# A change to a kernel

A Trainium2 kernel in raw Bass. Each change is traced through the code before it is run; then its result is given, and at the end why.

## The inputs

From the reference program:

~~~python
D_MODEL = 1024
BATCH = 1
SEQ = 512
DEPTH = 1
DEC_BATCH = 8
DEC_SEQ = 8
PAST_LEN = 4096
PAGE_SIZE = 128
HEAD_DIM = 64
N_HEADS_FOX = 8
N_HEADS_DIL = 8
DIL_PATTERNS = ((128, 1), (512, 4), (2048, 16))
N_GROUPS = len(DIL_PATTERNS)
D_FOX = N_HEADS_FOX * HEAD_DIM
D_DIL = N_HEADS_DIL * HEAD_DIM
D_FF = 4 * D_MODEL
ROPE_THETA = 10000.0
EPS = 1e-6
Q_BLOCK = 128
FORGET_BIAS_MIN = 2.0
FORGET_BIAS_MAX = 9.0
D_IN = 3 * D_FOX + N_HEADS_FOX + N_GROUPS * 3 * D_DIL + 2 * D_MODEL
kernel_name = "fox_dilated_gated_hybrid_step"
_drawn_inputs = setup_inputs
def setup_inputs(seed: int = 0) -> dict:
    key = jax.random.key(seed)
    ks = iter(jax.random.split(key, 32))
    nrm = lambda shape, scale=1.0: scale * jax.random.normal(next(ks), shape, jnp.float32)
    n_pages = PAST_LEN // PAGE_SIZE
    n_phys = -(-5 * DEC_BATCH * n_pages // 4)
    head_bias = jnp.linspace(FORGET_BIAS_MIN, FORGET_BIAS_MAX, N_HEADS_FOX, dtype=jnp.float32)
    inp = {}
    inp['x_prompt'] = nrm((BATCH, SEQ, D_MODEL))
    inp['x_sample'] = nrm((DEC_BATCH, DEC_SEQ, D_MODEL))
    inp['cache_fox_k'] = nrm((DEPTH, n_phys, PAGE_SIZE, N_HEADS_FOX, HEAD_DIM))
    inp['cache_fox_v'] = nrm((DEPTH, n_phys, PAGE_SIZE, N_HEADS_FOX, HEAD_DIM))
    inp['cache_fox_logf'] = jax.nn.log_sigmoid(head_bias + nrm((DEPTH, n_phys, PAGE_SIZE, N_HEADS_FOX), 0.5))
    for g, (w, _r) in enumerate(DIL_PATTERNS):
        inp['cache_win%d_kv' % (g + 1)] = nrm((DEPTH, DEC_BATCH, min(w, PAST_LEN), 2, N_HEADS_DIL, HEAD_DIM))
    inp['page_table'] = jax.random.permutation(next(ks), n_phys)[: DEC_BATCH * n_pages].reshape(
        DEC_BATCH, n_pages).astype(jnp.int32)
    inp['norm1_g'] = 1.0 + nrm((DEPTH, D_MODEL), 0.05)
    inp['w_in'] = nrm((DEPTH, D_MODEL, D_IN), D_MODEL ** -0.5)
    inp['b_forget'] = head_bias + nrm((DEPTH, N_HEADS_FOX), 0.1)
    inp['qn_fox_g'] = 1.0 + nrm((DEPTH, HEAD_DIM), 0.05)
    inp['kn_fox_g'] = 1.0 + nrm((DEPTH, HEAD_DIM), 0.05)
    inp['qn_dil_g'] = 1.0 + nrm((DEPTH, N_GROUPS, HEAD_DIM), 0.05)
    inp['kn_dil_g'] = 1.0 + nrm((DEPTH, N_GROUPS, HEAD_DIM), 0.05)
    inp['w_branch_a'] = nrm((DEPTH, D_FOX, D_MODEL), D_FOX ** -0.5)
    inp['w_branch_b'] = nrm((DEPTH, D_DIL, D_MODEL), D_DIL ** -0.5)
    inp['w_out'] = nrm((DEPTH, D_MODEL, D_MODEL), D_MODEL ** -0.5)
    inp['norm2_g'] = 1.0 + nrm((DEPTH, D_MODEL), 0.05)
    inp['w_up'] = nrm((DEPTH, D_MODEL, D_FF), D_MODEL ** -0.5)
    inp['w_down'] = nrm((DEPTH, D_FF, D_MODEL), D_FF ** -0.5)
    return inp
def setup_inputs(seed=0):
    import zlib
    import numpy as np
    out = dict(_drawn_inputs(seed))
    spreads = {}
    factors = {'qn_fox_g': 8.0, 'qn_dil_g': 8.0}
    for name, (base, spread) in spreads.items():
        noise = np.random.default_rng([zlib.crc32(name.encode()), seed]).standard_normal(out[name].shape)
        drawn = base * np.exp(spread * noise) if base else spread * noise
        out[name] = __import__('jax').numpy.asarray(drawn.astype(out[name].dtype))
    for name, factor in factors.items():
        out[name] = (out[name] * factor).astype(out[name].dtype)
    return out
~~~

## The kernel

This version passes the check below. Parts that the changes do not touch are left out, as marked.

~~~python
from contextlib import ExitStack
import numpy as np
import concourse.bass as bass
from concourse import mybir
F32 = mybir.dt.float32
F32R = mybir.dt.float32r
I32 = mybir.dt.int32
ALU = mybir.AluOpType
ACT = mybir.ActivationFunctionType
AX = mybir.AxisListType
P = 128
D_MODEL = 1024
SEQ = 512
DEC_BATCH = 8
DEC_SEQ = 8
# ... lines 16 to 18 left out
HEADS = 8
HEAD_DIM = 64
D_HEADS = HEADS * HEAD_DIM
PAIRS = HEADS // 2
DIL = ((128, 1), (512, 4), (2048, 16))
SETS = 1 + len(DIL)
# ... lines 25 to 28 left out
KT = D_MODEL // P
N_SAMPLE = DEC_BATCH * DEC_SEQ
N_TOK = SEQ + N_SAMPLE
# ... lines 32 to 35 left out
Q_TILES = SEQ // P
# ... lines 37 to 48 left out
RESIDUES = DIL[1][1]
NATURAL_SETS = 2
# ... lines 51 to 61 left out
def project_tokens(nc, a, sem, ident, qk_raw, k_raw, pages, early_in):
    with ExitStack() as ctx:
        def sb(name, shape, dt=F32):
            return ctx.enter_context(nc.sbuf_tensor(name, shape, dt))
# ... lines 66 to 150 left out
        def slab_source(n):
            if n < N_SLABS:
                s, j = n // 6, n % 6
                col = s * 3 * D_HEADS + (HEADS if s else 0) + (j // 2) * D_HEADS
                rows = w_in[(j % 2) * 512:(j % 2) * 512 + 512, col:col + D_HEADS]
# ... lines 156 to 171 left out
        def _(sp):
# ... lines 173 to 222 left out
            def copy_windows(b):
                for g in (0, 1):
                    keep = DIL[g][0] - DEC_SEQ
# ... lines 226 to 458 left out
        def _(ve):
# ... lines 460 to 542 left out
            with ve.Fori(0, SETS) as s:
                for c in range(2):
                    scale = (float(HEAD_DIM) ** -0.5, 1.0)[c]
# ... lines 546 to 587 left out
        def _(pe):
# ... lines 589 to 650 left out
            def half_chunk(s, c, half):
                slot = half
                first = s == 0 and c == 0 and half == 0
# ... lines 654 to 705 left out
FOX, WIN = 0, 1
# ... lines 707 to 711 left out
WIN_NEW = len(DIL) * DEC_SEQ
# ... lines 713 to 717 left out
NEW_VALUES_AT = (9, 11)
# ... lines 719 to 757 left out
        for behind, stage in stages:
# ... lines 759 to 770 left out
def straight(runs, length, *stages):
    for n in range(runs * length + max(behind for behind, _ in stages)):
        for behind, stage in stages:
            at, i = divmod(n - behind, length)
            if 0 <= at < runs:
                stage(at, i)
# ... lines 777 to 780 left out
def raw_part(of_keys, s):
    return 2 * of_keys + (s < NATURAL_SETS)
# ... lines 783 to 789 left out
def load_group(nc, sp, a, what, raw, slots, pages, held_pages, b, i):
# ... lines 791 to 804 left out
    rows = a["windows"][w][0, bass.ds(b, 1)].rearrange("a (m r) k h d -> m (a r) k (h d)", r=DIL[w][1])
    sp.dma_start(raw[:, i % RAW_RING, 0:tiles, :], rows[:, at:at + tiles, 0 if what == "K" else 1, :]).then_inc(slots[i % RAW_RING], 16)
def attend_sample(nc, a, sem, ident, o_t, qk_raw, ahead, k_raw, pages, early_in):
    with ExitStack() as ctx:
        def sb(name, shape, dt=F32):
            return ctx.enter_context(nc.sbuf_tensor(name, shape, dt))
# ... lines 811 to 852 left out
        o_ps = ps("o_ps", [P, 512])
# ... lines 854 to 937 left out
        def _(gp):
# ... lines 939 to 941 left out
            def lay_queries(kind, b):
                sets = slice(0, 1) if kind == FOX else slice(1, SETS)
                view = q_st[:, sets, :].rearrange("p s (q n) -> p s q n", n=144)
                for hh in range(2):
                    rows = slice(64 * hh, 64 * hh + 64)
# ... lines 947 to 965 left out
            def values_lo(b, i):
                slot, tiles = i % VV_RING, group_tiles(i)
                if isinstance(b, int) and b == 0 and i == 0:
                    gp.wait_ge(vs_stored, 16 * 2 * SETS)
                if not late_values(b, i):
                    done(gp, v_hi, group_index(b, i))
                    gp.tensor_tensor(vv_lo[:, slot, 0:tiles, :], v_raw[:, i % RAW_RING, 0:tiles, :], vv_hi[:, slot, 0:tiles, :].bitcast(F32),
                                     ALU.subtract).then_inc(v_lo, 1)
                if i in NEW_VALUES_AT:
                    done(gp, v_summed, group_index(b, LAST) - PER_BATCH)
                    gp.wait_ge(new_zeroed, 3)
                    hold(gp)
                    kind, first, count = ((FOX, 0, DEC_SEQ), (WIN, DEC_SEQ, WIN_NEW))[NEW_VALUES_AT.index(i)]
                    rows = a["vn_s"][b].rearrange("c r d -> r c d").bitcast(F32R)
                    gp.dma_start(vn[0:count, :, kind, :], rows[first:first + count]).then_inc(vn_in, 16)
# ... lines 981 to 989 left out
            gp.tensor_tensor(kn_lo[:], kn_raw, kn_hi[:].bitcast(F32), ALU.subtract).then_inc(parts_lo, 1)
# ... lines 991 to 994 left out
            def first_pair(j):
                def stage(b, i):
                    if b == DEC_BATCH - 1 and i == LAST:
                        piece_lo(gp, ahead, 0, j)
# ... lines 999 to 1001 left out
        def _(act):
# ... lines 1003 to 1005 left out
            for dst, src in ((qn_hi, qn_raw), (kn_hi, kn_raw)):
                act.activation(dst[:], src, ACT.Copy).then_inc(parts_hi, 1)
            def load_bias(b, i):
# ... lines 1009 to 1013 left out
                rows = a["sfx_s"][bass.ds(b, 1), :, :, cols].rearrange("a h c n -> (a h c) n").unsqueeze(1)
# ... lines 1015 to 1020 left out
            def out_low(b, i):
# ... lines 1022 to 1029 left out
                act.activation(o_low[:], o_ps[HT:2 * HT, :], ACT.Copy, scale=r_den[HT:2 * HT, kind:kind + 1]).then_inc(o_low_done, 1)
            def exponentials(b, i):
# ... lines 1032 to 1037 left out
            def keys_hi(b, i):
                if isinstance(b, int) and b == 0 and i == 6:
                    act.wait_ge(sample_v_in, 16)
                    act.activation(vs_hi, vs_raw, ACT.Copy).then_inc(vs_hi_done, 1)
# ... lines 1042 to 1049 left out
                act.activation(kt_hi[:, slot, :, 0:n], ktp[:, i % 2, :, 0:n], ACT.Copy).then_inc(k_hi, 1)
            def values_hi(b, i):
                slot, tiles = i % VV_RING, group_tiles(i)
                if isinstance(b, int) and b == 0 and i == 0:
                    act.wait_ge(vs_stored, 16 * 2 * SETS)
                arrived(act, v_in, b, i)
                done(act, v_summed, group_index(b, i) - VV_RING)
                act.activation(vv_hi[:, slot, 0:tiles, :], v_raw[:, i % RAW_RING, 0:tiles, :], ACT.Copy).then_inc(v_hi, 1)
            def first_pair(j):
                def stage(b, i):
                    if b < DEC_BATCH - 1 or i < LAST:
                        return
                    if j == 0:
                        done(act, s_done, group_index(b, LAST))
                    piece_hi(act, ahead, j)
# ... lines 1065 to 1068 left out
        def _(ve):
# ... lines 1070 to 1073 left out
            ve.tensor_tensor(qn_lo[:], qn_raw, qn_hi[:].bitcast(F32), ALU.subtract).then_inc(parts_lo, 1)
            def keys_lo(b, i):
                slot, n = i % KT_RING, group_tiles(i) * P
                done(ve, k_hi, group_index(b, i))
                ve.tensor_tensor(kt_lo[:, slot, :, 0:n], ktp[:, i % 2, :, 0:n], kt_hi[:, slot, :, 0:n].bitcast(F32),
                                 ALU.subtract).then_inc(k_lo, 1)
# ... lines 1080 to 1110 left out
            def scores_sum(b, i):
# ... lines 1112 to 1122 left out
                for at, lo, hi, part in lots:
                    last = ve.tensor_tensor_reduce(out=scores[kind][:, at:at + hi - lo], in0=s_ps[0:HT, i % S_RING, lo:hi], in1=s_tmp[:, i % 2, lo:hi],
                                                   scale=1.0, scalar=-3.0e38, op0=ALU.add, op1=ALU.max, accum_out=mx_parts[:, part:part + 1])
                last.then_inc(s_done, 1)
            def probs_lo(b, i):
# ... lines 1128 to 1132 left out
                ve.tensor_tensor(pt[:, slot, 0:tiles, 1, :], pt_ps[:, 0:tiles * HT].rearrange("p (i n) -> p i n", n=HT),
                                 pt[:, slot, 0:tiles, 0, :].bitcast(F32), ALU.subtract).then_inc(p_lo, 1)
            def values_lo(b, i):
                if not late_values(b, i):
                    return
                slot, tiles = i % VV_RING, group_tiles(i)
                done(ve, v_hi, group_index(b, i))
                ve.tensor_tensor(vv_lo[:, slot, 0:tiles, :], v_raw[:, i % RAW_RING, 0:tiles, :], vv_hi[:, slot, 0:tiles, :].bitcast(F32),
                                 ALU.subtract).then_inc(v_lo_late, 1)
# ... lines 1142 to 1150 left out
            def denominator(b, i):
# ... lines 1152 to 1157 left out
                for rows in (slice(0, HT), slice(HT, 2 * HT)):
                    ve.reciprocal(r_den[rows, kind:kind + 1], den[:, kind:kind + 1]).then_inc(r_den_done, 1)
# ... lines 1160 to 1172 left out
            def out_diagonal(b, i):
# ... lines 1174 to 1178 left out
                for hh in range(2):
                    rows = slice(64 * hh, 64 * hh + 64)
# ... lines 1181 to 1190 left out
        def _(pe):
            for s in (k_turned, k_scored, p_turned, v_summed):
                pe.sem_inc(s, PER_BATCH)
            def turn_probs(b, i):
# ... lines 1195 to 1205 left out
                if group_last(i):
                    n, rows = tiles * P, new_rows(i)
# ... lines 1208 to 1256 left out
SPREAD, NEAR, FAR = 0, 1, 2
FOX_TILES = Q_TILES * (Q_TILES + 1) // 2
GROUPS = ((SPREAD, (0, 1)), (SPREAD, (2, 3)), (NEAR, (2, 3)), (NEAR, (0, 1)), (FAR, (3,)), (FAR, (2,)), (FAR, (0, 1)))
STEPS = len(GROUPS)
S_BANKS, T_BANKS, STATS = 3, 2, 3
FIRST_SLOT = (0, 2 * Q_TILES, 4 * Q_TILES - 1)
P_SLOTS = FIRST_SLOT[FAR] + FOX_TILES + 3
SPREAD_JOBS, NEAR_JOBS, FAR_JOBS = ((0,), (1,), (2, 3)), ((0, 2), (1, 3)), ((0, 1), (2, 3))
SPREAD_BEHIND, NEAR_BEHIND, FAR_BEHIND = (6, 7, 9), (10, 11), (12, 13)
KEEP_BEHIND, EXP_P_BEHIND, TURN_BEHIND, LOW_BEHIND = 1, 2, 4, 5
PART_ORDER = (2, 3, 1, 0)
PIECES = ((0, 2), (0, 3), (None, 2), (None, 3), (0, 1), (None, 1), (0, 0), (None, 0), (1, 2), (1, 3), (1, 1), (1, 0))
PIECE_STEP = (0, 0, 1, 1, 2, 4, 5, 7, 3, 4, 5, 7)
# ... lines 1270 to 1275 left out
PIECES_BEHIND, FIRST_PIECES_BEHIND = 8, 16
# ... lines 1277 to 1282 left out
HI_OF = {None: "k_hi", 0: "q_hi", 1: "upper_hi"}
def raw_cols(ahead, hh, s):
    rows = slice(0, P) if hh is None else slice(64 * hh, 64 * hh + 64)
    return ahead["raw"][rows, 1 if hh is None else 0, s * SEQ:(s + 1) * SEQ]
def part_of(ahead, p, part, hh, s):
    return ahead["k"][p % 2][:, part, s] if hh is None else ahead["q"][64 * hh:64 * hh + 64, part, hh, s]
def clear_part(ve, ahead, n):
    hh, sets = n // 2, slice(0, NATURAL_SETS) if n % 2 else slice(NATURAL_SETS, SETS)
    ve.memset(ahead["q"][64 - 64 * hh:128 - 64 * hh, :, hh, sets].bitcast(F32), 0.0).then_inc(ahead["zeroed"], 1)
def piece_hi(act, ahead, j):
    hh, s = PIECES[j]
    act.wait_ge(ahead["raw_in"][raw_part(hh is None, s)], 16)
    act.activation(part_of(ahead, 0, 0, hh, s), raw_cols(ahead, hh, s), ACT.Copy).then_inc(ahead[HI_OF[hh]], 1)
def piece_lo(eng, ahead, p, j):
    hh, s = PIECES[j]
    eng.wait_ge(ahead[HI_OF[hh]], sum(h == hh for h, _ in PIECES) * p + sum(h == hh for h, _ in PIECES[:j + 1]))
    done = ahead["upper_lo" if hh == 1 else "part_lo"]
    eng.tensor_tensor(part_of(ahead, p, 1, hh, s), raw_cols(ahead, hh, s), part_of(ahead, p, 0, hh, s).bitcast(F32), ALU.subtract).then_inc(done, 1)
def unit_tiles(kind, n):
    if kind == SPREAD:
# ... lines 1303 to 1307 left out
def unit_cols(i, n):
    kind, units = GROUPS[i]
    first = sum(len(unit_tiles(kind, m)) for m in units if units.index(m) < units.index(n)) * P
    return slice(first, first + len(unit_tiles(kind, n)) * P)
# ... lines 1312 to 1314 left out
def early_prompt(nc, raw_at, qk_raw):
# ... lines 1316 to 1322 left out
    ahead = dict(raw=qk_raw, share_last=at("share_last3", [P, 3, SEQ], F32, offset=tail_at),
                 spread_last=at("spread_last3", [P, SEQ], F32, offset=tail_at + 4 * 3 * SEQ),
                 rows_last=at("rows_last3", [P, P], F32, offset=tail_at + 4 * 4 * SEQ), q=at("q_parts3", [P, 2, 2, SETS, SEQ], F32R, offset=q_at),
                 k=[at(f"k_parts3{n}", [P, 2, SETS, SEQ], F32R, offset=(k_at, small_at + SMALL_ROOM)[n]) for n in range(2)],
                 masks=at("masks3", [P, 4 * P], F32, offset=small_at),
                 bias=at("bias3", [P, 2, FOX_TILES * P], F32, offset=small_at + 4 * (4 * P)))
    for name in ("q_hi", "k_hi", "part_lo", "upper_hi", "upper_lo", "zeroed", "masks_in", "shares_sent", "share_in"):
        ahead[name] = nc.alloc_semaphore(f"ahead_{name}")
    for name, count in (("raw_in", 4), ("bias_in", 2)):
        ahead[name] = [nc.alloc_semaphore(f"ahead_{name}{n}") for n in range(count)]
    return ahead
def by_residue(x):
    return x.rearrange("p (m r) -> p r m", r=RESIDUES)
def by_part(x):
    return x.rearrange("p (r m) -> p r m", r=RESIDUES)
# ... lines 1338 to 1340 left out
def attend_prompt(nc, a, sem, ident, o_t, ahead, o_all, w_raw, slab_loaded, lead):
    with ExitStack() as ctx:
        def sb(name, shape, dt=F32):
            return ctx.enter_context(nc.sbuf_tensor(name, shape, dt))
        def ps(name, shape):
            return ctx.enter_context(nc.psum_tensor(name, shape, F32))
        base = nc.sbuf_base
        share = sb("share3", [P, 3, SEQ])
        o_spread = sb("o_spread3", [P, 2, SEQ])
        stat = sb("stat3", [P, STATS, 3, 2, Q_TILES])
# ... lines 1351 to 1357 stand in the diff
        sb("query_room3", [P, 2, 2, SETS, SEQ])
        v_hi = sb("v_hi3", [P, V_RING, Q_TILES, P], F32R)
        v_lo = sb("v_lo3", [P, V_RING, Q_TILES, P], F32R)
        sb("key_room3", [P, (GAP + SMALL_ROOM) // 4 + 2 * 2 * SETS * SEQ])
        v_raw = w_raw[:, 1].rearrange("p (s t n) -> p s t n", s=SETS, t=Q_TILES)
        probs = sb("probs3", [P, sum(group_cols(i) for i in range(STEPS))])
        pt_hi = sb("pt_hi3", [P, P_SLOTS, P], F32R)
        pt_lo = sb("pt_lo3", [P, P_SLOTS, P], F32R)
        q, k, masks, bias = (ahead[n] for n in ("q", "k", "masks", "bias"))
        raw_in, q_hi, k_hi, part_lo, upper_lo, zeroed, masks_in, bias_in = (ahead[n] for n in ("raw_in", "q_hi", "k_hi", "part_lo", "upper_lo", "zeroed", "masks_in", "bias_in"))
# ... lines 1368 to 1371 left out
        o_ps = ps("o_ps3", [P, 3, 512])
        v_in, v_hi_done, v_lo_done, held = sem("values_in3"), sem("v_hi_done3"), sem("v_lo_done3"), sem("held3")
        sample_kept, lead_hi, lead_w = sem("sample_kept3"), sem("lead_hi3"), sem("lead_w3")
        scored, kept, exp_done, turned, turned_hi, turned_lo = (
            sem(n) for n in ("scored3", "kept3", "exp_done3", "turned3", "turned_hi3", "turned_lo3"))
        weighed = [sem(f"weighed3{n}") for n in range(3)]
        copied = [sem(f"copied3{n}") for n in range(3)]
        diag_done, far_inverted = sem("diag_done3"), sem("far_inverted3")
# ... lines 1380 to 1387 stand in the diff
        def after(eng, s, count):
            if count > 0:
                eng.wait_ge(s, count)
        def rows_of(h):
            return slice(64 * (h % 2), 64 * (h % 2) + 64)
        def spread_of(p):
            return ahead["spread_last"][:] if p == PAIRS - 1 else o_spread[:, p % 2, :]
# ... lines 1395 to 1398 left out
        def turned_parts(i):
# ... lines 1400 to 1403 left out
            first = FIRST_SLOT[kind] + (2 * units[0] if kind == SPREAD else max(0, 2 * units[0] - 1))
            return [(slice(0, count * P), slice(first, first + count))]
        block = ctx.enter_context(nc.Block())
        @block.sync
        def _(sp):
# ... lines 1409 to 1433 left out
            def bias_ahead(h, i):
                if i == 0 and h + 2 < HEADS:
                    sp.wait_ge(kept, STEPS * (h + 1))
                    hold(sp)
                    load_bias_of(sp, a, ahead, h + 2)
            def send_near(h, i):
                if i == 0:
                    sp.wait_ge(near_kept, h + 1)
                    sp.dma_start(a["stat_s"][h].rearrange("c (q p) -> (c q) p", p=P), near_rows[0:NEAR_ROWS, h % 2, :]).then_inc(near_sent, 16)
            def take_near(h, i):
                if i == 0:
                    sp.wait_ge(near_sent, 16 * (h + 1))
                    after(sp, shares_done, h + 1 - STATS)
                    hold(sp)
                    sp.dma_start(near_stat[:, h % STATS], a["stat_s"][h].rearrange("c (m r) -> m c r", r=RESIDUES)).then_inc(near_in, 16)
            def send_shares(h, i):
                if i == 0:
                    sp.wait_ge(shares_kept, h + 1)
                    sp.dma_start(a["share_s"][h].rearrange("c (r m) -> (c r) m", m=P), rows_out(h)).then_inc(shares_sent, 16)
            def take_shares(h, i):
                if i == 0 and h < HEADS - 1:
                    sp.wait_ge(shares_sent, 16 * (h + 1))
                    after(sp, scaled, h // 2)
# ... lines 1457 to 1462 left out
            straight(HEADS, STEPS, (1, raw_keys_ahead), (4, raw_queries_ahead), (6, values_ahead), (8, bias_ahead), (9, send_near), (10, take_near),
# ... lines 1464 to 1467 left out
        def _(gp):
            def pieces_lo(j):
                def stage(h, i):
                    p = h // 2 + 1
                    if i == 0 and h % 2 == 0 and p < PAIRS:
                        piece_lo(gp, ahead, p, j)
                        if j in PARTNER:
                            n = PARTNER.index(j)
                            gp.wait_ge(part_lo, LOWER_PIECES * p + j + 1)
                            piece_lo(gp, ahead, p, LOWER_PIECES + n)
                            gp.wait_ge(upper_lo, UPPER_PIECES * p + n + 1)
                return PIECES_BEHIND + PIECE_STEP[j] + 1, stage
            def values_lo(w, first):
                def stage(h, i):
                    p = 0 if first else h // 2 + 1
                    if i == 0 and h % 2 == 0 and p < PAIRS and not (first and h):
                        gp.wait_ge(v_hi_done, SETS * p + w + 1)
                        gp.tensor_tensor(v_lo[:, v_slot(p, w)], v_raw[:, w], v_hi[:, v_slot(p, w)].bitcast(F32), ALU.subtract).then_inc(v_lo_done, 1)
                return (FIRST_V_AT if first else V_AT)[w] + 1, stage
            def mask_diagonals(h, i):
                if i:
                    return
                tiles = bias[:, h % 2, :].rearrange("p (t n) -> p t n", n=P)
                causal = masks[:, 0:P].unsqueeze(1).to_broadcast([P, 2, P])
                gp.wait_ge(bias_in[h % 2], 16 * (h // 2 + 1))
# ... lines 1493 to 1506 stand in the diff
                gp.wait_ge(gap_exp, h + 1)
                gp.tensor_tensor(parts[:, 0, :], gap[:, 0, :], near_stat[:, h % STATS, 1, :], ALU.mult)
                gp.tensor_tensor(parts[:, 1, :], gap[:, 1, :], stat[:, h % STATS, SPREAD, 1, :], ALU.mult).then_inc(parts_done, 1)
                gp.wait_ge(parts_done, h + 1)
                gp.tensor_tensor(whole[:], parts[:, 0, :], parts[:, 1, :], ALU.add).then_inc(whole_done, 1)
            def divide(h, i):
                if i:
                    return
                gp.wait_ge(whole_inverted, h + 1)
                after(gp, shares_turned, h - 1)
                gp.tensor_tensor(shares[:, h % 2, 1:3, :], gap[:], r_whole[:].unsqueeze(1).to_broadcast([P, 2, RESIDUES]), ALU.mult).then_inc(shares_done, 1)
            def scale(h, i):
# ... lines 1519 to 1522 left out
                gp.wait_ge(copied[SPREAD], h + 1)
                x, near, far = by_part(o_spread[:, p % 2, :]), by_residue(o_all[:, PAIRS + p, 0:SEQ]), o_all[:, p, 0:SEQ]
                gp.tensor_tensor(x, x, by_part(share[:, 2, :]), ALU.mult)
                gp.wait_ge(copied[NEAR], h + 1)
                gp.tensor_tensor(near, near, by_part(share[:, 1, :]), ALU.mult).then_inc(scaled_apart, 1)
                gp.wait_ge(scaled_apart, p + 1)
                gp.tensor_tensor(near, near, x, ALU.add)
                gp.wait_ge(copied[FAR], h + 1)
                gp.tensor_tensor(far, far, share[:, 0, :], ALU.mult).then_inc(scaled, 1)
            def weights_lo(h, i):
                if h == HEADS - 1 and i == 0:
                    gp.wait_ge(lead_w, 1)
                    gp.tensor_tensor(w0_lo[:], w_raw[:, 0], w0_hi[:].bitcast(F32), ALU.subtract)
# ... lines 1536 to 1542 stand in the diff
                kind, units = GROUPS[i]
                act.wait_ge(kept, STEPS * h + i + 1)
                if kind == FAR:
                    after(act, far_inverted, h + 1 - STATS)
                for n in units:
                    x, (least_of, sum_of) = probs[:, prob_cols(i, n)], (stat[:, h % STATS, kind, c, n:n + 1] for c in range(2))
                    last = act.activation(x, x, ACT.Exp, scale=-1.0, bias=least_of, accum_out=sum_of)
                last.then_inc(exp_done, 1)
            def turns_hi(h, i):
                kind = GROUPS[i][0]
                jobs = len((SPREAD_JOBS, NEAR_JOBS, FAR_JOBS)[kind])
                after(act, weighed[kind], jobs * h - (1 if kind == SPREAD and i == 0 else 0))
                act.wait_ge(turned, STEPS * h + i + 1)
                for cols, places in turned_parts(i):
                    last = act.activation(pt_hi[:, places, :], t_ps[:, (STEPS * h + i) % T_BANKS, cols].rearrange("p (k n) -> p k n", n=P), ACT.Copy)
                last.then_inc(turned_hi, 1)
            def first_hi(j):
                def stage(h, i):
                    if h == 0 and i == 0:
                        piece_hi(act, ahead, j)
                return FIRST_PIECE_STEP[j - LOWER_PIECES], stage
            def pieces_hi(j):
                def stage(h, i):
                    p, (hh, s) = h // 2 + 1, PIECES[j]
                    if i or h % 2 or p == PAIRS:
                        return
                    act.wait_ge(raw_in[raw_part(hh is None, s)], 16 * (p + 1))
                    if hh is None:
                        after(act, scored, 2 * STEPS * (p - 1))
                    else:
                        act.wait_ge(scored, STEPS * (2 * p - 2 + hh) + {2: 2, 3: 2, 1: 4, 0: STEPS}[s])
                    act.activation(part_of(ahead, p, 0, hh, s), raw_cols(ahead, hh, s), ACT.Copy).then_inc(ahead[HI_OF[hh]], 1)
                return PIECES_BEHIND + PIECE_STEP[j], stage
            def values_hi(w, first):
                def stage(h, i):
                    p = 0 if first else h // 2 + 1
                    if i == 0 and h % 2 == 0 and p < PAIRS and not (first and h):
                        act.wait_ge(v_in, 16 * SETS * (p + 1))
                        old_pair, old = divmod(SETS * p + w - V_RING, SETS)
                        if old_pair >= 0:
                            kind = (SPREAD, SPREAD, NEAR, FAR)[old]
                            act.wait_ge(weighed[kind], len((SPREAD_JOBS, NEAR_JOBS, FAR_JOBS)[kind]) * 2 * (old_pair + 1))
                        act.activation(v_hi[:, v_slot(p, w)], v_raw[:, w], ACT.Copy).then_inc(v_hi_done, 1)
# ... lines 1586 to 1600 stand in the diff
                    act.wait_ge(part_lo, LOWER_PIECES * PAIRS)
                    act.wait_ge(upper_lo, UPPER_PIECES * PAIRS)
                    act.activation(w0_hi[:], w_raw[:, 0], ACT.Copy).then_inc(lead_w, 1)
            def split_lead(h, i):
                if h < HEADS - 1 or i < STEPS - 1:
                    return
                act.wait_ge(scored, STEPS * HEADS)
                act.wait_ge(sample_kept, 1)
                act.wait_ge(scaled, PAIRS - 1)
                for kind in (FOX, WIN):
# ... lines 1611 to 1618 stand in the diff
            def keep(h, i):
                at, (kind, units) = STEPS * h + i, GROUPS[i]
                if at == 0:
                    ve.wait_ge(masks_in, 16)
                if i == 0:
                    after(ve, shares_done, h + 1 - STATS)
                if i == STEPS - 3:
                    ve.wait_ge(diag_done, h + 1)
                if h:
                    ve.wait_ge(turned, at - STEPS + 1)
                ve.wait_ge(scored, at + 1)
                hold(ve)
                for n in units:
# ... lines 1632 to 1635 left out
                    else:
                        added = masks[:, 0:2 * P] if kind == SPREAD else masks[:, 4 * P - wide:4 * P]
                    last = ve.tensor_tensor_reduce(out=probs[:, prob_cols(i, n)], in0=s_ps[:, at % S_BANKS, cols], in1=added,
                                                   scale=-1.0, scalar=3.0e38, op0=ALU.add, op1=ALU.min, accum_out=stat[:, h % STATS, kind, 0, n:n + 1])
                last.then_inc(kept, 1)
            def clear_rest(n):
                def stage(h, i):
                    if h == 0 and i == 0:
                        clear_part(ve, ahead, n + 1)
                return ZERO_STEP[n], stage
            def keep_shares(h, i):
                if i == 0:
                    ve.wait_ge(shares_turned, h + 1)
                    ve.wait_ge(turned_hi, min(STEPS * (h + 2), STEPS * HEADS))
                    after(ve, shares_sent, 16 * (h - 1))
                    ve.tensor_copy(rows_out(h), t_ps[0:SHARE_ROWS, (STEPS * (h + 2) - 1) % T_BANKS, SEQ - P:SEQ]).then_inc(shares_kept, 1)
            def turns_lo(h, i):
                at = STEPS * h + i
                ve.wait_ge(turned_hi, at + 1)
                if i == 3:
                    ve.wait_ge(near_turned, h + 1)
                    after(ve, near_sent, 16 * (h - 1))
                    ve.tensor_copy(near_rows[0:NEAR_ROWS, h % 2, :], t_ps[0:NEAR_ROWS, at % T_BANKS, SEQ - P:SEQ]).then_inc(near_kept, 1)
                for cols, places in turned_parts(i):
# ... lines 1660 to 1673 stand in the diff
                        piece_lo(ve, ahead, 0, j)
                return FIRST_PIECE_STEP[j - LOWER_PIECES] + 1, stage
            def invert_far(h, i):
                if i == 0:
# ... lines 1678 to 1692 stand in the diff
                    ve.tensor_copy(o_all[rows_of(h), PAIRS + h // 2, 0:SEQ], o_ps[rows_of(h), NEAR, :]).then_inc(copied[NEAR], 1)
            def copy_far(h, i):
# ... lines 1695 to 1701 stand in the diff
            ve.tensor_tensor(left_lo[:, part, 0:N_TOK], o_all[:, part, :], left_hi[:, part, 0:N_TOK].bitcast(F32), ALU.subtract)
        @block.tensor
        def _(pe):
            def score(h, i):
                at, p, (kind, units) = STEPS * h + i, h // 2, GROUPS[i]
                if i in (0, 2, 4):
# ... lines 1708 to 1710 left out
                after(pe, kept, at - S_BANKS + 1)
                hold(pe)
                for n in units:
                    cols = unit_cols(i, n)
                    if kind == SPREAD:
# ... lines 1716 to 1722 left out
                last.then_inc(scored, 1)
            def turn(h, i):
                at = STEPS * h + i
                pe.wait_ge(exp_done, at + 1)
                after(pe, turned_lo, at - T_BANKS + 1)
                hold(pe)
                if i == 3:
                    pe.transpose(t_ps[0:NEAR_ROWS, at % T_BANKS, SEQ - P:SEQ], stat[:, h % STATS, NEAR].rearrange("p c q -> p (c q)"), ident[:]).then_inc(near_turned, 1)
                first = prob_cols(i, GROUPS[i][1][0]).start
                for n in range(group_cols(i) // P):
                    last = pe.transpose(t_ps[:, at % T_BANKS, n * P:(n + 1) * P], probs[:, first + n * P:first + (n + 1) * P], ident[:])
                last.then_inc(turned, 1)
            def turn_shares(h, i):
                if i == 0:
                    pe.wait_ge(shares_done, h + 1)
                    pe.wait_ge(far_inverted, h + 1)
                    pe.wait_ge(turned_lo, min(STEPS * (h + 2) - T_BANKS, STEPS * HEADS))
                    pe.transpose(t_ps[0:SHARE_ROWS, (STEPS * (h + 2) - 1) % T_BANKS, SEQ - P:SEQ], shares[:, h % 2].rearrange("p c q -> p (c q)"), ident[:]).then_inc(shares_turned, 1)
            def weigh_spread(job):
                def residues(h, i):
# ... lines 1743 to 1746 left out
                    pe.wait_ge(turned_lo, STEPS * h + 1 + job // 2)
                    if job == 0:
                        after(pe, copied[SPREAD], h)
                    hold(pe)
                    for r in SPREAD_JOBS[job]:
                        for j, s in enumerate(range(NATURAL_SETS, SETS)):
                            for m, (v, x) in enumerate(((v_hi, pt_hi), (v_lo, pt_hi), (v_hi, pt_lo))):
                                last = pe.matmul(o_ps[:, SPREAD, r * P:(r + 1) * P], v[:, v_slot(p, j), r, :], x[:, FIRST_SLOT[SPREAD] + 2 * r + j, :],
                                                 start=(j == 0 and m == 0), stop=(j == 1 and m == 2))
                    last.then_inc(weighed[SPREAD], 1)
                return SPREAD_BEHIND[job], residues
            def weigh_near(job):
                def key_rows(h, i):
# ... lines 1760 to 1763 left out
                    pe.wait_ge(turned_lo, STEPS * h + 4)
                    if job == 0:
                        after(pe, copied[NEAR], h)
                    hold(pe)
                    for kt in NEAR_JOBS[job]:
                        count, first = min(2, Q_TILES - kt), FIRST_SLOT[NEAR] + 2 * kt
                        for m, (v, x) in enumerate(((v_hi, pt_hi), (v_lo, pt_hi), (v_hi, pt_lo))):
                            last = pe.matmul(o_ps[:, NEAR, kt * P:(kt + count) * P], v[:, v_slot(p, 2), kt, :], x[:, first:first + count, :],
                                             start=(kt == 0 and m == 0), stop=(kt == Q_TILES - 1 and m == 2))
                    last.then_inc(weighed[NEAR], 1)
                return NEAR_BEHIND[job], key_rows
            def weigh_far(job):
                def key_rows(h, i):
# ... lines 1777 to 1780 left out
                    pe.wait_ge(turned_lo, STEPS * (h + 1))
# ... lines 1782 to 1784 left out
                    for kt in FAR_JOBS[job]:
                        count, first = Q_TILES - kt, FIRST_SLOT[FAR] + 4 * kt
# ... lines 1787 to 1789 left out
                    last.then_inc(weighed[FAR], 1)
# ... lines 1791 to 1800 left out
def finish(nc, a, sem, ident, ahead, o_raw, w_raw, slab_loaded, lead):
    with ExitStack() as ctx:
        def sb(name, shape, dt=F32):
            return ctx.enter_context(nc.sbuf_tensor(name, shape, dt))
# ... lines 1805 to 1810 left out
        first = sb("first4", [P, 2, N_TOK])
# ... lines 1812 to 1833 left out
        win_lo, scaled_apart, scaled = sem("win_lo4"), sem("scaled_apart4"), sem("scaled4")
# ... lines 1835 to 1838 left out
        def _(sp):
# ... lines 1840 to 1856 left out
            def load_out(n):
                rows = a["w_out"][0][(n % 2) * 512:(n % 2) * 512 + 512, (n // 2) * 512:(n // 2) * 512 + 512]
# ... lines 1859 to 1876 left out
            with sp.Fori(0, FF_GROUPS) as g:
# ... lines 1878 to 1881 left out
                for i in range(4):
                    rows = a["w_down"][0][bass.ds(g * D_MODEL + (i % 2) * 512, 512), (i // 2) * 512:(i // 2) * 512 + 512]
# ... lines 1884 to 1895 left out
        def _(gp):
            gp.memset(h[N_SAMPLE:, Q_TILES, :], 0.0).then_inc(pad_zeroed, 1)
            gp.wait_ge(pad_zeroed, 1)
            def split_lo(n, slot):
                gp.wait_ge(slab_hi_done, n + 1)
                gp.tensor_tensor(w_lo[slot][:], w_raw[:, slot, :], w_hi[slot][:].bitcast(F32), ALU.subtract).then_inc(slab_lo_done, 1)
# ... lines 1902 to 1907 left out
        def _(act):
            def slab_part(n, rounds, slot):
                transfers = rounds + min(rounds, 2) if isinstance(rounds, int) else rounds + 2
                act.wait_ge(slab_loaded[slot], 16 * transfers)
                act.activation(w_hi[slot][:], w_raw[:, slot, :], ACT.Copy).then_inc(slab_hi_done, 1)
            act.sem_inc(slab_hi_done, 1)
            for kind in (FOX, WIN):
                act.wait_ge(scaled, kind + 1)
                act.activation(left_hi[:, (kind + 1) * PAIRS - 1, 0:N_TOK], o_raw[:, (kind + 1) * PAIRS - 1, :], ACT.Copy).then_inc(o_hi_done, 1)
            slab_part(1, 1, 1)
            for f in range(KT):
                act.wait_ge(gated, f + 1)
                act.activation(right_hi[:, f, 0:N_TOK], first[:, f % 2, :], ACT.Copy).then_inc(mix_hi, 1)
# ... lines 1921 to 1929 left out
            def turned_hi(t):
                r = tile_rows(t)
                for u in (2 * t, 2 * t + 1):
                    act.wait_ge(hn_turned, u + 1)
                    act.activation(left_hi[:, 4 * (u % 2):4 * (u % 2) + 4, t * P:t * P + r],
                                   acc[:, 3 + 2 * (u % 2), :].rearrange("p (k n) -> p k n", k=4)[:, :, 0:r], ACT.Copy).then_inc(hn_hi, 1)
            act.wait_ge(eps_set, 1)
            act.activation(std[:, 0:1], eps_col[:], ACT.Sqrt)
            def mean_square(t):
# ... lines 1939 to 1943 left out
                act.activation(std[:, t:t + 1], ss[:, t:t + 1], ACT.Sqrt, scale=1.0 / D_MODEL, bias=eps_col[:]).then_inc(std_done, 1)
# ... lines 1945 to 1953 left out
            for g in range(FF_GROUPS):
# ... lines 1955 to 1959 left out
                for f in range(KT):
# ... lines 1961 to 1964 left out
                    if g == 0 and f < 2:
                        act.activation(first[:, f, 0:FIRST_TOK], acc[:, b, 0:FIRST_TOK], ACT.Relu)
                        act.activation(first[:, f, FIRST_TOK:], acc[:, b + 1, 0:N_TOK - FIRST_TOK], ACT.Relu).then_inc(relu_done, 1)
                    else:
                        act.activation(by_half(first[:, f % 2, :]), acc[:, b:b + 2, 0:HALF_TOK], ACT.Relu).then_inc(relu_done, 1)
                    act.wait_ge(u_squared, 8 * g + f + 1)
                    act.activation(right_hi[:, f, 0:N_TOK], second[:, f % 2, :], ACT.Copy).then_inc(u_hi, 1)
# ... lines 1972 to 1976 left out
        def _(ve):
# ... lines 1978 to 1982 left out
            ve.tensor_tensor(left_lo[:, part, 0:N_TOK], o_raw[:, part, :], left_hi[:, part, 0:N_TOK].bitcast(F32), ALU.subtract).then_inc(win_lo, 1)
            share, x = ahead["share_last"], by_part(ahead["spread_last"][:])
            far, near = o_raw[:, PAIRS - 1, 0:SEQ], by_residue(o_raw[:, KT - 1, 0:SEQ])
            ve.wait_ge(ahead["share_in"], 16 * HEADS)
            ve.tensor_tensor(far, far, share[:, 0, :], ALU.mult).then_inc(scaled, 1)
            ve.tensor_tensor(x, x, by_part(share[:, 2, :]), ALU.mult)
            ve.tensor_tensor(near, near, by_part(share[:, 1, :]), ALU.mult).then_inc(scaled_apart, 1)
            ve.wait_ge(scaled_apart, 1)
            ve.tensor_tensor(near, near, x, ALU.add).then_inc(scaled, 1)
            for kind in (FOX, WIN):
                last_pair = (kind + 1) * PAIRS - 1
                ve.wait_ge(o_hi_done, kind + 1)
                ve.tensor_tensor(left_lo[:, last_pair, 0:N_TOK], o_raw[:, last_pair, :], left_hi[:, last_pair, 0:N_TOK].bitcast(F32), ALU.subtract).then_inc(o_lo_done, 1)
            for f in range(KT):
# ... lines 1997 to 2005 left out
                ve.tensor_tensor(first[:, f % 2, :], first[:, f % 2, :], second[:, f % 2, :], ALU.add).then_inc(gated, 1)
                ve.wait_ge(mix_hi, f + 1)
                mixed_lo(f, first).then_inc(mix_lo, 1)
# ... lines 2009 to 2018 left out
            def turned_lo(t):
                r = tile_rows(t)
                for u in (2 * t, 2 * t + 1):
                    ve.wait_ge(hn_hi, u + 1)
                    part = (slice(None), slice(4 * (u % 2), 4 * (u % 2) + 4), slice(t * P, t * P + r))
                    ve.tensor_tensor(left_lo[part], acc[:, 3 + 2 * (u % 2), :].rearrange("p (k n) -> p k n", k=4)[:, :, 0:r],
                                     left_hi[part].bitcast(F32), ALU.subtract).then_inc(hn_lo, 1)
# ... lines 2026 to 2056 left out
            with ve.Fori(0, FF_GROUPS) as g:
                for f in range(KT):
                    ve.wait_ge(relu_done, 8 * g + f + 3)
                    ve.wait_ge(u_lo, 8 * g + f + 1)
                    ve.tensor_tensor(second[:, f % 2, :], first[:, f % 2, :], first[:, f % 2, :], ALU.mult).then_inc(u_squared, 1)
# ... lines 2062 to 2231 left out
def build(nc, aps, scratch_kind=None):
# ... lines 2233 to 2238 left out
    with nc.sbuf_tensor("ident", [P, P], F32) as ident:
        raw_at = nc.sbuf_base
        with nc.cleanup_on_exit(), nc.sbuf_tensor("qk_raw3", [P, 2, SETS * SEQ], F32) as qk_raw, nc.sbuf_tensor("o_t", [P, 2, PAIRS, N_SAMPLE], F32) as o_t:
# ... lines 2242 to 2251 left out
            with nc.sbuf_tensor("o_all", [P, KT, N_TOK], F32) as o_all, nc.sbuf_tensor("w_raw4", [P, 2, SLAB], F32) as w_raw:
# ... lines 2253 to 2274 left out
~~~

## The check

Each version is built for the chip and then run in the instruction-level simulator with its race detector on. The run must end, and the outputs must be finite and agree with the reference within bounds. A version can fail by a data race, a semaphore race, a deadlock, NaN or inf, wrong values, a read of memory that it has not written, or a refusal by the build. The simulator fills memory that was never written with NaN and refuses most reads of bytes that still belong to an earlier tile.

## Change 1, to the kernel above

~~~diff
--- before.py
+++ after.py
@@ -1351,7 +1351,7 @@
         near_stat = sb("near_stat3", [P, STATS, 2, RESIDUES])
         near_rows = sb("near_rows3", [P, 2, P])
         share_rows = sb("share_rows3", [P, 2, P])
-        least, whole, r_whole = (sb(n, [P, RESIDUES]) for n in ("least3", "whole3", "r_whole3"))
+        apart, whole, r_whole = (sb(n, [P, RESIDUES]) for n in ("apart3", "whole3", "r_whole3"))
         gap, parts = (sb(n, [P, 2, RESIDUES]) for n in ("gap3", "parts3"))
         shares = sb("shares3", [P, 2, 3, RESIDUES])
         sb("below_queries3", [P, (base + LEFT_ROOM - nc.sbuf_base) // 4])
@@ -1380,8 +1380,8 @@
         shares_sent, share_in = ahead["shares_sent"], ahead["share_in"]
         near_turned, near_kept, near_sent, near_in, shares_turned, shares_kept = (
             sem(n) for n in ("near_turned3", "near_kept3", "near_sent3", "near_in3", "shares_turned3", "shares_kept3"))
-        least_done, gap_done, gap_exp, parts_done, whole_done, whole_inverted, shares_done = (
-            sem(n) for n in ("least_done3", "gap_done3", "gap_exp3", "parts_done3", "whole_done3", "whole_inverted3", "shares_done3"))
+        apart_done, gap_sides, gap_exp, parts_done, whole_done, whole_inverted, shares_done = (
+            sem(n) for n in ("apart_done3", "gap_sides3", "gap_exp3", "parts_done3", "whole_done3", "whole_inverted3", "shares_done3"))
         scaled_apart, scaled = sem("scaled_apart3"), sem("scaled3")
         def hold(eng):
             eng.sem_inc(held, 1)
@@ -1493,14 +1493,12 @@
                 for part in (slice(0, 3, 2), slice(5, 10, 4)):
                     last = gp.tensor_tensor(tiles[:, part], tiles[:, part], causal, ALU.add)
                 last.then_inc(diag_done, 1)
-            def gaps(h, i):
+            def differ(h, i):
                 if i:
                     return
-                near, spread = near_stat[:, h % STATS, 0, :], stat[:, h % STATS, SPREAD, 0, :]
-                gp.wait_ge(least_done, h + 1)
-                after(gp, shares_done, h)
-                gp.tensor_tensor(gap[:, 0, :], least[:], near, ALU.subtract)
-                gp.tensor_tensor(gap[:, 1, :], least[:], spread, ALU.subtract).then_inc(gap_done, 1)
+                gp.wait_ge(near_in, 16 * (h + 1))
+                after(gp, gap_sides, h)
+                gp.tensor_tensor(apart[:], near_stat[:, h % STATS, 0, :], stat[:, h % STATS, SPREAD, 0, :], ALU.subtract).then_inc(apart_done, 1)
             def weights(h, i):
                 if i:
                     return
@@ -1536,7 +1534,7 @@
             gp.wait_ge(masks_in, 16)
             gp.tensor_copy(o_all[:, :, SEQ:N_TOK], o_t[:].rearrange("p k q n -> p (k q) n")).then_inc(sample_kept, 1)
             straight(HEADS, STEPS, (3, mask_diagonals), *(pieces_lo(j) for j in range(LOWER_PIECES)),
-                     *(values_lo(w, first) for w in range(SETS) for first in (True, False)), (13, gaps), (14, weights), (15, divide), (23, scale), (7, weights_lo))
+                     *(values_lo(w, first) for w in range(SETS) for first in (True, False)), (13, differ), (14, weights), (15, divide), (23, scale), (7, weights_lo))
         @block.scalar
         def _(act):
             def exponentials(h, i):
@@ -1586,15 +1584,12 @@
                 return (FIRST_V_AT if first else V_AT)[w], stage
             def gap_exponentials(h, i):
                 if i == 0:
-                    act.wait_ge(gap_done, h + 1)
-                    act.activation(gap[:], gap[:], ACT.Exp).then_inc(gap_exp, 1)
-            def copy_spread(h, i):
-                if i:
-                    return
-                p, rows = h // 2, rows_of(h)
-                after(act, scaled, p - 1)
-                act.wait_ge(weighed[SPREAD], len(SPREAD_JOBS) * (h + 1))
-                act.activation(spread_of(p)[rows], o_ps[rows, SPREAD, :], ACT.Copy).then_inc(copied[SPREAD], 1)
+                    act.wait_ge(apart_done, h + 1)
+                    after(act, shares_done, h)
+                    act.activation(gap[:, 0, :], apart[:], ACT.Relu)
+                    act.activation(gap[:, 1, :], apart[:], ACT.Relu, scale=-1.0).then_inc(gap_sides, 1)
+                    act.wait_ge(gap_sides, h + 1)
+                    act.activation(gap[:], gap[:], ACT.Exp, scale=-1.0).then_inc(gap_exp, 1)
             def split_weights(h, i):
                 if h == HEADS - 1 and i == 0:
                     act.wait_ge(slab_loaded[0], 32)
@@ -1611,8 +1606,8 @@
                     part = slice(kind * PAIRS, (kind + 1) * PAIRS - 1)
                     act.activation(left_hi[:, part, 0:N_TOK], o_all[:, part, :], ACT.Copy).then_inc(lead_hi, 1)
             straight(HEADS, STEPS, *(first_hi(j) for j in range(LOWER_PIECES, len(PIECES))),
-                     (EXP_P_BEHIND, exponentials), (TURN_BEHIND, turns_hi), (14, gap_exponentials), (10, copy_spread),
-                     *(pieces_hi(j) for j in range(len(PIECES)) if PIECES[j][0] is None), *(values_hi(w, first) for w in range(SETS) for first in (True, False)),
+                     (EXP_P_BEHIND, exponentials), (TURN_BEHIND, turns_hi), (14, gap_exponentials),
+                     *(pieces_hi(j) for j in range(len(PIECES))), *(values_hi(w, first) for w in range(SETS) for first in (True, False)),
                      (6, split_weights), (TURN_BEHIND + 5, split_lead))
         @block.vector
         def _(ve):
@@ -1660,14 +1655,6 @@
                     last = ve.tensor_tensor(pt_lo[:, places, :], t_ps[:, at % T_BANKS, cols].rearrange("p (k n) -> p k n", n=P),
                                             pt_hi[:, places, :].bitcast(F32), ALU.subtract)
                 last.then_inc(turned_lo, 1)
-            def queries_hi(j):
-                def stage(h, i):
-                    p, (hh, s) = h // 2 + 1, PIECES[j]
-                    if i == 0 and h % 2 == 0 and p < PAIRS:
-                        ve.wait_ge(raw_in[raw_part(0, s)], 16 * (p + 1))
-                        ve.wait_ge(scored, STEPS * (2 * p - 2 + hh) + {2: 2, 3: 2, 1: 4, 0: STEPS}[s])
-                        ve.tensor_copy(part_of(ahead, p, 0, hh, s), raw_cols(ahead, hh, s)).then_inc(ahead[HI_OF[hh]], 1)
-                return PIECES_BEHIND + PIECE_STEP[j], stage
             def first_upper_lo(j):
                 def stage(h, i):
                     if h == 0 and i == 0:
@@ -1678,15 +1665,15 @@
                     ve.wait_ge(exp_done, STEPS * (h + 1))
                     after(ve, shares_turned, h - 1)
                     ve.reciprocal(shares[:, h % 2, 0, :], stat[:, h % STATS, FAR, 1, :]).then_inc(far_inverted, 1)
-            def least_of_both(h, i):
-                if i == 0:
-                    ve.wait_ge(near_in, 16 * (h + 1))
-                    after(ve, gap_done, h)
-                    ve.tensor_tensor(least[:], near_stat[:, h % STATS, 0, :], stat[:, h % STATS, SPREAD, 0, :], ALU.min).then_inc(least_done, 1)
             def invert_whole(h, i):
                 if i == 0:
                     ve.wait_ge(whole_done, h + 1)
                     ve.reciprocal(r_whole[:], whole[:]).then_inc(whole_inverted, 1)
+            def copy_spread(h, i):
+                if i == 0:
+                    after(ve, scaled, h // 2 - 1)
+                    ve.wait_ge(weighed[SPREAD], len(SPREAD_JOBS) * (h + 1))
+                    ve.tensor_copy(spread_of(h // 2)[rows_of(h)], o_ps[rows_of(h), SPREAD, :]).then_inc(copied[SPREAD], 1)
             def copy_near(h, i):
                 if i == 0:
                     ve.wait_ge(weighed[NEAR], len(NEAR_JOBS) * (h + 1))
@@ -1695,7 +1682,7 @@
                 if i == 0:
                     ve.wait_ge(weighed[FAR], len(FAR_JOBS) * (h + 1))
                     ve.tensor_copy(o_all[rows_of(h), h // 2, 0:SEQ], o_ps[rows_of(h), FAR, :]).then_inc(copied[FAR], 1)
-            straight(HEADS, STEPS, *(clear_rest(n) for n in range(3)), (KEEP_BEHIND, keep), (18, keep_shares), (LOW_BEHIND, turns_lo), (9, invert_far), (12, least_of_both), (15, invert_whole), (12, copy_near), (14, copy_far), *(queries_hi(j) for j in range(len(PIECES)) if PIECES[j][0] is not None),
+            straight(HEADS, STEPS, *(clear_rest(n) for n in range(3)), (KEEP_BEHIND, keep), (18, keep_shares), (LOW_BEHIND, turns_lo), (9, invert_far), (15, invert_whole), (10, copy_spread), (12, copy_near), (14, copy_far),
                      *(first_upper_lo(j) for j in range(LOWER_PIECES, len(PIECES))))
             part = slice(FOX * PAIRS, (FOX + 1) * PAIRS - 1)
             ve.wait_ge(lead_hi, 1)
~~~

### Trace

1. The hunks in order.
- 1351: SBUF name `least3` becomes `apart3`, still [P, RESIDUES] = 16 B a partition for 4 floats. No space changes.
- 1380: semaphores `least_done`, `gap_done` become `apart_done`, `gap_sides`. The count is the same.
- 1493 and 1536: the gp stage `gaps` becomes `differ`, still 13 steps behind. It waits `near_in` and `gap_sides`, writes `apart`.
- 1586: the act stage `gap_exponentials` now writes `gap` three times. `copy_spread` leaves act.
- 1611: act runs `pieces_hi(j)` for all 12 pieces instead of only those with `None`.
- 1660: `queries_hi` leaves ve.
- 1678: `least_of_both` leaves ve, and with it ve's wait on `near_in`. `copy_spread` enters ve at 10.
- 1695: ve's stage list follows.

2. Is the arithmetic the same? Row 0 of the statistics is a minimum of negated scores. Formerly `gap[:, 0]` was exp(min(near, spread) - near). Now `apart` = near - spread, and near - min(near, spread) equals relu(apart), so exp(-relu(apart)) is the same. Side 1 uses relu(-apart) = spread - min. For near = 5, spread = 3 both forms give exp(-2) and 1. Both exponents are at most 0, so nothing overflows.

3. Are the operands legal? `apart` and `gap` are SBUF float32, Relu and Exp take immediate scales, and gp touches no PSUM. The Trainium skill (ScalarE: Activation LUTs) lists relu as filler in every table set. ve reads `o_ps` as its one PSUM input. All are legal.

4. `gap` on act, head h. The write waits `after(act, shares_done, h)`: nothing for h = 0, 1 for h = 1, 7 for h = 7. `shares_done` = h means `divide` of head h-1 has read `gap`. Its `weights` reads are earlier, through `parts_done`, `whole_done`, `whole_inverted`. The in-place Exp stands behind `act.wait_ge(gap_sides, h + 1)`, whose increment sits on the second Relu. ScalarE's queue is strict FIFO, and the Exp reads only after that completion. gp then waits `gap_exp`. This is closed by those waits.

5. `apart`: gp rewrites it for head h after `gap_sides` = h, when both Relus of head h-1 have finished. Reading `stat[..., SPREAD, 0, :]` on gp: `near_in` follows `near_sent`, `near_kept`, `near_turned`, `exp_done` of step 3 and so `kept` for steps 0 and 1. The writers are ordered first. Reuse of `stat` and `near_stat` slots waits `shares_done` at h + 1 - STATS, which lies behind `differ`.

6. `copy_spread` on ve: bank SPREAD is rewritten only after `after(pe, copied[SPREAD], h)`, and ve waits `weighed[SPREAD]` = 3(h+1). The old guard `scaled` >= p-1 is kept. At n = 7h+10 the matmuls are at 7h+9 and need `turned_lo` through step 1 of the head, which ve passed by 7h+6. No cycle follows.

7. `pieces_hi` for queries on act: the waits on `raw_in[raw_part(False, s)]` and `scored` are the same numbers as ve had. For p = 1, piece (1, 0) waits `scored` = 14, reached by PE for step 13; act runs it at n = 15. Before it, `gap_exponentials` of h = 0 stands at n = 14 and needs gp at 13. gp pieces up to that point need act pieces of n = 12 or less. No loop appears.

8. The removed wait on ve: does anything lean on it beyond `least`? `near_in` is one semaphore, raised by 16 per head by DMAs from SP. A wait for 16(h+1) is sound only if DMA h+1 cannot be in flight then. `take_near(h+1)` waits `near_sent` 16(h+2) and `shares_done` h-1. `near_sent` follows `near_kept` = h+2, raised by ve in `turns_lo(h+1, 3)`, at n = 7(h+1)+3+5 = 7h+15. Formerly `least_of_both(h)` stood at n = 7h+12 on ve, so ve had seen `near_in` = 16(h+1) before letting the next transfer start.

9. Does another line now supply that order? Take h = 6: gp's `differ` is at n = 55 and waits 112; the next transfer is for head 7.
- ve reaches `turns_lo(7, 3)` at n = 57. `invert_whole(6)`, which does depend on `near_in`, is also at n = 57 but later in the stage list, so after the increment of `near_kept`.
- act: ve waits `turned_hi` for (7, 3), issued at n = 56 ahead of `gap_exponentials(6)` in the same step.
- PE: `turn_shares(6)` needs `turned_lo` 54, which ve reaches only at n = 58, so nothing ve needs at 57 can follow it.
- gp to ve: `diag_done` 8 comes from n = 52, before `differ(6)`.
- `keep_shares(5)` gives only head 5's shares.
- SP: `shares_done` 5 concerns head 4. `bias_ahead` has no further load.

10. Could SP be held by the left-out stages? For early heads, raw key or value reloads may wait on gp counts after `differ`; those lines are not printed. For the last pair there is no next pair to load. The slab loads and the positions of the share stages are not printed either; the printed waits give no order.

11. What follows for h = 6? `near_in` can stand at 96 with two transfers of 16 in flight. The wait for 112 can then be met by increments of head 7's transfer mixed with head 6's. The Trainium skill (DMA: Bandwidth & Descriptors) says exactly this about two DMAs sharing a semaphore, and that completion is not FIFO per issuing engine; one queue is therefore no defence. The destinations differ (slots 0 and 1), but the wait would not prove slot 0 landed, so the read of `near_stat` is unordered as well.

12. Weighing: arithmetic, `gap`, `apart`, the moved copies and the moved query pieces hold. The one fault is the wait on `near_in`, moved off the engine that gated the next transfer. On a usual schedule the earlier transfer lands long before, so values would be right; a detector of semaphore order should object first. The remaining doubt is an order hidden in unprinted SP lines. The forecast is a semaphore race on `near_in`.

Verdict before the run: it fails with a semaphore race (chance of passing: 24 in 100).

### Result

The version failed with a semaphore race.

~~~text
SemaphoreRace: SP (I-20140) increments semaphore 151:near_in3 from 32 to 48 and is not ordered after Pool (I-20306)'s wait for it >= 32, which can be met by SP (I-20116) (incremented it to 32) and also by this update: on hardware the wait may pass after either.
~~~

## Trying a fix

Steps 8 to 11 found it: Pool's wait for `near_in3` >= 32 is `differ(1)`, and SP's update from 32 to 48 is `take_near(2)`. The repair must order each transfer after its predecessors' increments; SP waiting in `take_near` supplies that at the source, independent of the reader.

~~~diff
--- before.py
+++ after.py
@@ -1444,4 +1444,5 @@
                 if i == 0:
                     sp.wait_ge(near_sent, 16 * (h + 1))
+                    after(sp, near_in, 16 * h)
                     after(sp, shares_done, h + 1 - STATS)
                     hold(sp)
~~~

For head 2 SP now waits for `near_in` >= 32 before raising it to 48, so that update follows the increments Pool's wait counts; every head gets the same order. Head 0 waits for nothing. No cycle arises, since SP issued the awaited transfers itself earlier and they need nothing further. No space or count changes. What remains is a second fault hidden by this one, perhaps around the moved copies or query pieces, where some lines are left out. Chance of passing: 87 in 100.

The patched version passed the check.

The run confirms that the race on `near_in` is gone and that no other fault shows; the patched version was not run on a chip. The patch cures the fault and keeps the whole change. It gives up the overlap of two `near_in` transfers in flight, which the kernel before the change did not allow either, and SP's later stages stand behind that wait. The try's "must" is too strict: ordering each transfer after the reader's wait would also do. One semaphore per slot of `near_stat`, with each wait's count adapted, would be another mend.

## Why change 1 failed

The deciding rule, from how the detector treats a wait for at least a count: an increment that the wait did not count, but by which it can also be met, must be ordered after the wait, or after the increments that it counted. Before the change ve's own wait in `least_of_both`, ahead of `near_kept`, supplied the first. The Trainium skill (DMA: Bandwidth & Descriptors) gives the chip side: without such order a chip could read stale `near_stat`.

The trace in hindsight. The forecast was right. Steps 8 and 9 decided it, by asking what else leaned on ve's removed wait. Step 9 and the order that step 8 traces through ve hold on a recount. One sentence of step 8 is too strict: it calls the wait sound only if the next DMA cannot be in flight then. The next DMA may be in flight if it is ordered after the increments that the wait counts, and this is the order that the patch supplies. The worked pair was heads 6 and 7; the message names heads 1 and 2, with the same cause.

Step 10's doubt, that unprinted SP lines might order early heads, is settled for the named pair: they do not. Step 7's "act pieces of n = 12 or less" rests on `PARTNER`, whose values are not printed; the patched version keeps that move and ran to its end.

To carry over. When a wait on a semaphore shared by successive DMAs moves to another engine, check that the next DMA is still ordered after that wait or after the increments it counts, and put the real distances into a ring guard such as `h + 1 - STATS`.
